# A change to a kernel

A Trainium2 kernel in raw Bass. Each change is traced through the code before it is run; then its result is given, and at the end why.

## The inputs

From the reference program:

~~~python
D_MODEL = 1024
BATCH = 1
SEQ = 512
DEPTH = 2
DEC_BATCH = 1
DEC_SEQ = 64
PAST_LEN = 256
CHUNK = 64
EPS = 1e-6
ROPE_THETA = 10000.0
D_FF = 2816
NEG = -1e30
MLP_CHUNK = 128
A_GROUPS = 4
A_GDIM = 64
A_WIDTH = A_GROUPS * A_GDIM
B_HEADS = 8
B_KV_HEADS = 2
B_HEAD_DIM = 64
B_GROUP = B_HEADS // B_KV_HEADS
B_Q = B_HEADS * B_HEAD_DIM
B_KV = B_KV_HEADS * B_HEAD_DIM
WINDOW = 128
C_HEADS = 4
C_Q_LORA = 384
C_KV_LORA = 128
C_NOPE = 64
C_ROPE = 32
C_V = 64
MLA_Q_BLOCK = 128
SPLIT_SIZES = (A_WIDTH, A_WIDTH, B_Q, B_KV, B_KV, C_Q_LORA, C_KV_LORA, C_ROPE)
D_IN = sum(SPLIT_SIZES)
D_MIX = A_WIDTH + B_Q + C_HEADS * C_V
kernel_name = "hymba_chunk_stream_encoder_step"
_drawn_inputs = setup_inputs
def setup_inputs(seed: int = 0) -> dict:
    key = jax.random.key(seed)
    ks = iter(jax.random.split(key, 32))
    def nrm(shape, scale):
        return jax.random.normal(next(ks), shape, jnp.float32) * scale
    def gain(shape):
        return 1.0 + nrm(shape, 0.02)
    swa_c = min(WINDOW, PAST_LEN)
    return {
        "x_prompt": nrm((BATCH, SEQ, D_MODEL), 1.0),
        "x_sample": nrm((DEC_BATCH, DEC_SEQ, D_MODEL), 1.0),
        "cache_swa_k": nrm((DEPTH, DEC_BATCH, swa_c, B_KV_HEADS, B_HEAD_DIM), 1.0),
        "cache_swa_v": nrm((DEPTH, DEC_BATCH, swa_c, B_KV_HEADS, B_HEAD_DIM), 1.0),
        "cache_mla_ckv": nrm((DEPTH, DEC_BATCH, PAST_LEN, C_KV_LORA), 1.0),
        "cache_mla_kpe": nrm((DEPTH, DEC_BATCH, PAST_LEN, C_ROPE), 1.0),
        "norm_ffn1": gain((DEPTH, D_MODEL)),
        "w1_gate": nrm((DEPTH, D_MODEL, D_FF), D_MODEL ** -0.5),
        "w1_up": nrm((DEPTH, D_MODEL, D_FF), D_MODEL ** -0.5),
        "w1_down": nrm((DEPTH, D_FF, D_MODEL), D_FF ** -0.5),
        "norm_mix": gain((DEPTH, D_MODEL)),
        "w_in": nrm((DEPTH, D_MODEL, D_IN), D_MODEL ** -0.5),
        "cm_w_s": nrm((DEPTH, A_GROUPS, MLP_CHUNK, MLP_CHUNK), MLP_CHUNK ** -0.5),
        "cm_b": 1.0 + nrm((DEPTH, A_GROUPS, MLP_CHUNK), 0.1),
        "swa_sink": nrm((DEPTH, B_HEADS), 0.5),
        "mla_norm_q": gain((DEPTH, C_Q_LORA)),
        "mla_w_uq": nrm((DEPTH, C_Q_LORA, C_HEADS * (C_NOPE + C_ROPE)), C_Q_LORA ** -0.5),
        "mla_w_uk": nrm((DEPTH, C_HEADS, C_KV_LORA, C_NOPE), C_KV_LORA ** -0.5),
        "mla_w_uv": nrm((DEPTH, C_HEADS, C_KV_LORA, C_V), C_KV_LORA ** -0.5),
        "mla_norm_kv": gain((DEPTH, C_KV_LORA)),
        "w_out": nrm((DEPTH, D_MIX, D_MODEL), D_MIX ** -0.5),
        "norm_ffn2": gain((DEPTH, D_MODEL)),
        "w2_gate": nrm((DEPTH, D_MODEL, D_FF), D_MODEL ** -0.5),
        "w2_up": nrm((DEPTH, D_MODEL, D_FF), D_MODEL ** -0.5),
        "w2_down": nrm((DEPTH, D_FF, D_MODEL), D_FF ** -0.5),
        "norm_final": gain((D_MODEL,)),
    }
def setup_inputs(seed=0):
    import zlib
    import numpy as np
    out = dict(_drawn_inputs(seed))
    spreads = {}
    factors = {'norm_ffn1': 4.591,
     'swa_sink': 64.0,
     'mla_norm_q': 8.0,
     'mla_norm_kv': 2.875,
     'norm_ffn2': 5.832,
     'norm_final': 7.832,
     'cache_swa_k': 4.142,
     'cache_swa_v': 3.46,
     'cache_mla_ckv': 6.667,
     'cache_mla_kpe': 8.0,
     'cm_b': 4.206}
    for name, (base, spread) in spreads.items():
        noise = np.random.default_rng([zlib.crc32(name.encode()), seed]).standard_normal(out[name].shape)
        drawn = base * np.exp(spread * noise) if base else spread * noise
        out[name] = __import__('jax').numpy.asarray(drawn.astype(out[name].dtype))
    for name, factor in factors.items():
        out[name] = (out[name] * factor).astype(out[name].dtype)
    return out
~~~

## The kernel

This version passes the check below. Parts that the changes do not touch are left out, as marked.

~~~python
from contextlib import ExitStack
import concourse.bass as bass
import numpy as np
from concourse import mybir
F32 = mybir.dt.float32
F32R = mybir.dt.float32r
ACT = mybir.ActivationFunctionType
ALU = mybir.AluOpType
AX_X = mybir.AxisListType.X
P = 128
D_MODEL, D_FF, DEPTH = 1024, 2816, 2
SEQ, DEC = 512, 64
NT = SEQ + DEC
HALF = NT // 2
KD = D_MODEL // P
# ... lines 16 to 30 left out
TILES = [(t * P, min(P, NT - t * P)) for t in range(5)]
# ... lines 32 to 44 left out
KP = KD // 2
PHASE = 7 * SETS
A11, A12, S1, S2, S3, S4, A22 = range(7)
B11, B21, B22, T1, T2, T3, T4 = range(7)
ALONE, FIRST, SECOND, THIRD = range(4)
# ... lines 50 to 52 left out
PRODUCTS = {A11: (B11, ALONE, None), A12: (B21, FIRST, 0), S1: (T1, SECOND, 0), S2: (T2, FIRST, 1),
            S3: (T3, SECOND, 1), S4: (B22, THIRD, 0), A22: (T4, THIRD, 1)}
C11, C12, C21, C22, U2, U4, U3, P1 = range(8)
def is_plain(layer, w):
    return w == 1 or layer == 0
def plain_before(layer, w):
    return layer + w
def set_number(layer, w, i, b):
    return layer * (2 * SETS) + (w * SETS + b) + 2 * i
# ... lines 62 to 89 left out
MIX = [t.partition("@")[0] for t in PLAN]
# ... lines 91 to 96 left out
    t0, nq = TILES[i]
# ... lines 98 to 101 left out
    t0, nq = TILES[i]
# ... lines 103 to 139 left out
for slots in (SLOT_ENDS, SLOT_STARTS):
    order = [slots[s] for s in MIX if s in slots]
# ... lines 142 to 205 left out
G_FFN1, G_MIX, G_FFN2, G_Q, G_KV = 0, 24, 40, 56, 62
N_GAINS = 64
def build(nc, a, outs):
    ctx = ExitStack()
    with ctx:
# ... lines 211 to 214 left out
        U = NT * 4
# ... lines 216 to 228 left out
        rms = sb("rms", [P, NT])
        sq_sum = sb("sq_sum", [P, NT])
        sq_tmp = sb("sq_tmp", [P, NT])
        ident = sb("ident", [P, P])
        root_tok = sb("root_tok", [P, 5])
        rot64 = sb("rot64", [P, P])
        rep32 = sb("rep32", [C_ROPE, P])
        mean_d = sb("mean_d", [P, P])
        gains = sb("gains", [P, N_GAINS])
        eps = sb("eps", [P, 1])
# ... lines 239 to 260 left out
        set_raw = [at("set_raw0", [P, KP, 2, 2 * P], F32, raw0), at("set_raw1", [P, KP, 2, 2 * P], F32, act0 + 40 * U)]
        ch = at("chunk_high", [P, 8, KP, P], F32R, high0)
        cl = at("chunk_low", [P, 8, KP, P], F32R, low0)
# ... lines 264 to 324 left out
        x_tok = at("x_tok", [P, 5, D_MODEL], F32, act0)
        g_rows = at("gain_rows", [N_GAINS, P], F32, act0 + 5 * D_MODEL * 4)
        y_tok = at("y_tok", [P, 5, D_MODEL], F32, act0)
        ps = [ctx.enter_context(nc.psum_tensor(f"pair{p}", [P, 2, 512], F32)) for p in range(4)]
        def halves(p):
            return ps[p][:, :, 0:HALF]
        def two(t):
            return t.rearrange("p (a n) -> p a n", a=2)
        def flat(p):
            return ps[p][:, :, :].rearrange("p a n -> p (a n)")
        def sem(name):
            return ctx.enter_context(nc.semaphore(name))
        waits_passed = sem("waits_passed")
# ... lines 338 to 344 stand in the diff
        sq_made, sq_added = sem("sq_made"), sem("sq_added")
        sum_done, root_done, rms_ready = sem("sum_done"), sem("root_done"), sem("rms_ready")
        g_scaled, silu_done, prod_ready = sem("g_scaled"), sem("silu_done"), sem("prod_ready")
        set_in = [sem(f"set_in{b}") for b in range(2)]
        chunk_high, chunk_sum, chunk_used = sem("chunk_high"), sem("chunk_sum"), sem("chunk_used")
        low_by_dve, low_by_pool = sem("low_by_dve"), sem("low_by_pool")
        left_made, out_made = sem("left_made"), sem("out_made")
        b12_high, b12_ready = sem("b12_high"), sem("b12_ready")
        t_even, t_odd, t_sum = sem("t_even"), sem("t_odd"), sem("t_sum")
        t_high = [sem(f"t_high{n}") for n in range(4)]
        t_ready = [sem(f"t_ready{n}") for n in range(7)]
        fh_ready, f_ready = sem("hidden_high_ready"), sem("hidden_ready")
        c_part_done = sem("c_part_done")
        cleared = sem("sq_sum_cleared")
# ... lines 359 to 367 stand in the diff
            eng.wait_ge(slot_used, layer * SLOTS + ahead + (RING + s + 1))
        def pe_did(eng, layer, name):
            if name in SLOT_ENDS:
# ... lines 371 to 380 left out
        N_MIX_IN = MIX_IN_FIRST + 16 * 3
        N_STORES = 9
        block = ctx.enter_context(nc.Block())
# ... lines 384 to 389 stand in the diff
                sp.dma_start(g_rows[row:row + src.shape[0], :], src).then_inc(gain_rows_in, 16)
            sp.dma_start(g_rows[2 * KD:3 * KD, :], a["norm_final"].rearrange("(m p) -> m p", p=P)).then_inc(gain_rows_in, 16)
            sp.dma_start(mean_d[:, :], a["const"][3]).then_inc(consts_in, 16)
            sp.dma_start(rot64[:, :], a["const"][1]).then_inc(consts_in, 16)
            sp.dma_start(rep32[:, :], a["const"][4, 0:C_ROPE]).then_inc(consts_in, 16)
            def into(s, layer, ahead, pairs):
                sp.wait_ge(low_ready, layer * SLOTS + ahead + (s + 1))
                stand_alone(sp)
                assert len(pairs) == slot_dmas(s)
                for dst, src in pairs:
                    sp.dma_start(dst, src).then_inc(raw_loaded[s % RAW], 16)
            def tiles(s, n, k0=0):
                return raw[s % RAW][:, k0 * P:(k0 + n) * P].rearrange("p (k c) -> p k c", c=P)
            def gate_up(layer, w, w_up, w_gate):
                def load(i, b):
                    cols = slice(i * 2 * P, (i + 1) * 2 * P) if isinstance(i, int) else bass.ds(i * (2 * P), 2 * P)
                    src = (w_up, w_gate)[b][layer].rearrange("(k p) n -> p k n", p=P)[:, :, cols]
                    stand_alone(sp)
# ... lines 408 to 419 stand in the diff
                load(0, 1)
                for b in range(2):
                    if is_plain(layer, w):
                        sp.wait_ge(low_by_pool, 2 * set_number(layer, w, 0, b) + 2)
                    else:
                        sp.wait_ge(low_by_dve, 5 * set_number(layer, w, 0, b) + 5)
                        sp.wait_ge(low_by_pool, 2 * set_number(layer, w, 0, b) + 2)
                    load(1, b)
                with sp.Fori(2, MP) as i:
                    for b in range(2):
                        sp.wait_ge(low_by_dve, 5 * set_number(layer, w, i, b) - 5)
                        sp.wait_ge(low_by_pool, 2 * set_number(layer, w, i, b) - 2)
                        load(i, b)
                sp.wait_ge(low_by_dve, 5 * set_number(layer, w, MP - 1, 1))
                sp.wait_ge(low_by_pool, 2 * set_number(layer, w, MP - 1, 1))
# ... lines 435 to 534 left out
            for t, (t0, n) in enumerate(TILES):
                sp.wait_ge(y_left, t + 1)
                sp.wait_ge(y_right, t + 1)
                dst = outs[0][0, t0:t0 + n, :] if t < 4 else outs[1][0]
                sp.dma_start(dst, y_tok[0:n, t, :]).then_inc(y_stored, 16)
            sp.wait_ge(mix_stored, 16 * N_STORES * DEPTH)
            sp.wait_ge(y_stored, 16 * len(TILES))
        @block.gpsimd
        def _(pool):
            pool.sem_inc(low_ready, RAW)
            low_of = lambda r, n: dict(out=wl[r % RING][:, 0:n], in0=raw[r % RAW][:, 0:n],
                                       in1=wh[r % RING][:, 0:n].bitcast(F32), op=ALU.subtract)
            def low(layer, s, ahead):
                pool.wait_ge(high_ready, layer * SLOTS + ahead + (s + 1))
                nc.gpsimd.tensor_tensor(**low_of(s, slot_size(s))).then_inc(low_ready, 1)
            def chunk_lows(q, b):
                for j in (A11, A12):
# ... lines 552 to 559 stand in the diff
                    nc.gpsimd.tensor_tensor(out=cl[:, js], in0=src, in1=ch[:, js].bitcast(F32), op=ALU.subtract).then_inc(low_by_pool, 1)
# ... lines 561 to 567 stand in the diff
                pool.wait_ge(low_ready, layer * SLOTS + (d + RAW + RING))
                for s in range(RING, 3 * KD):
                    low(layer, d + s, 0)
            for layer in range(DEPTH):
# ... lines 572 to 576 left out
        def _(act):
            def high(layer, s, ahead=0):
# ... lines 579 to 581 left out
                nc.scalar.activation(wh[s % RING][:, 0:n], raw[s % RAW][:, 0:n], ACT.Copy).then_inc(high_ready, 1)
# ... lines 583 to 595 left out
            def even(ph, p, count, gain_col):
# ... lines 597 to 599 left out
                nc.scalar.activation(tr[p // 2][:, p % 2, 0, B11, :], tf[p // 2][:, p % 2, 1, B11, :], ACT.Copy).then_inc(t_high[0], 1)
            def even_combined(ph, p):
                act.wait_ge(t_sum, ph * (4 * KP) + (4 * p + 1))
                nc.scalar.activation(tr[p // 2][:, p % 2, 0, T1, :], tf[p // 2][:, p % 2, 1, T1, :], ACT.Copy).then_inc(t_high[2], 1)
            def odd(ph, p, count, gain_col):
                act.wait_ge(h_ready, count + (2 * p + 2))
                nc.scalar.activation(tf[p // 2][:, p % 2, 1, B21:T1, :], two(h[:, 2 * p + 1, :]), ACT.Copy, scale=gain_at(gain_col + 2 * p + 1)).then_inc(t_odd, 1)
                act.wait_ge(t_odd, ph * KP + (p + 1))
                nc.scalar.activation(tr[p // 2][:, p % 2, 0, B21:T1, :], tf[p // 2][:, p % 2, 1, B21:T1, :], ACT.Copy).then_inc(t_high[1], 1)
            def combined(ph, p):
                act.wait_ge(t_sum, ph * (4 * KP) + (4 * p + 4))
                nc.scalar.activation(tr[p // 2][:, p % 2, 0, T2:, :], tf[p // 2][:, p % 2, 1, T2:, :], ACT.Copy).then_inc(t_high[3], 1)
            def chunk(q, b, j):
                if j in (A11, A12, A22):
                    act.wait_ge(set_in[b], 8 * q + (16 - 8 * b))
                    src = set_raw[b][:, :, int(j != A11), P:] if j == A22 else set_raw[b][:, :, int(j != A11), 0:P]
                else:
                    act.wait_ge(chunk_sum, 4 * q + (j - S1 + 1))
# ... lines 618 to 627 stand in the diff
                    c = 2 * i + (ph * KF + n)
                    act.wait_ge(g_scaled, c + 1)
                    g = acc[1][:, 2 * n:2 * n + 2, :]
                    nc.scalar.activation(g, g, ACT.Silu).then_inc(silu_done, 1)
                def during(i, b):
                    q = set_number(layer, w, i, b)
                    opens = isinstance(i, int) and i == 0
                    last = isinstance(i, int) and i == MP - 1 and b == 1
# ... lines 636 to 641 left out
                    nc.scalar.activation(acc[b][:, P1, :], ps[ALONE][:, b, 0:HALF], ACT.Copy).then_inc(left_made, 1)
# ... lines 643 to 658 left out
                    if b == 0 and not opens:
                        silu(i - 1, 0)
                        silu(i - 1, 1)
                    done(A12)
                    chunk(q + 1, 1 - b, A12)
                    if opens and b == 0:
# ... lines 665 to 672 stand in the diff
                                (lambda r: slot_done(act, layer, CC - 2 + r)) if w else (lambda r: None))
                    during(1, 0)
                    during(1, 1)
# ... lines 676 to 678 left out
                with act.Fori(2 if is_plain(layer, w) else 1, MP - 1) as i:
# ... lines 680 to 683 left out
            def split_hidden(ph, k):
                act.wait_ge(prod_ready, ph * KF + (k + 1))
                stand_alone(act)
                nc.scalar.activation(fh[:, k, :], hid[:, k, :], ACT.Copy).then_inc(fh_ready, 1)
# ... lines 688 to 700 left out
            def down_to_gate_up(layer):
                count, ph, gain_col = updates(layer, 2), 2 * layer + 2, layer * KD + (G_FFN1 + KD)
# ... lines 703 to 739 left out
            def opening(ph, q, count, gain_col, ahead, free):
                for p in range(KP):
                    act.wait_ge(h_ready, count + (2 * p + 1))
                    for half, (dst, signal) in enumerate(((tr[p // 2][:, p % 2, 0, B11, :], t_high[0]), (b12[:, p, 0, :], b12_high))):
                        nc.scalar.activation(dst, h[:, 2 * p, half * HALF:(half + 1) * HALF], ACT.Copy, scale=gain_at(gain_col + 2 * p)).then_inc(signal, 1)
                    ahead(2 * p)
                    act.wait_ge(h_ready, count + (2 * p + 2))
                    nc.scalar.activation(tr[p // 2][:, p % 2, 0, B21:T1, :], two(h[:, 2 * p + 1, :]), ACT.Copy, scale=gain_at(gain_col + 2 * p + 1)).then_inc(t_high[1], 1)
                    ahead(2 * p + 1)
                    if p in (1, 2):
                        free(p - 1)
                        plain_chunks(q, 0, p - 1)
                for m in range(KD):
                    square(m, count)
# ... lines 754 to 786 left out
            def mixing(layer):
# ... lines 788 to 800 left out
                for step in MIX:
# ... lines 802 to 813 left out
                    if kind == "z":
# ... lines 815 to 818 left out
                        else:
                            c = int(arg[2:])
                            dst = sq_tmp if c == 0 else sq_sum
# ... lines 822 to 835 left out
                    elif kind == "sumq":
                        dve_did(act, layer, "sumx.1")
                        for n, (src, width) in enumerate(((squares_tok, C_KV), (ps[p][:, 0, 0:5], C_Q))):
                            emit(nc.scalar.activation(roots[:, 5 * n:5 * n + 4], src[:, 0:4], ACT.Sqrt, bias=eps[:, 0:1],
                                                      scale=D_MODEL / width), f"{step}.{2 * n}")
                            emit(nc.scalar.activation(roots[0:DEC, 5 * n + 4:5 * n + 5], src[0:DEC, 4:5], ACT.Sqrt, bias=eps[0:DEC, 0:1],
                                                      scale=D_MODEL / width), f"{step}.{2 * n + 1}")
# ... lines 843 to 862 left out
                    elif kind == "ql":
                        pair, half = arg // 2, arg % 2
                        copy(qlT[:, 2 * pair:2 * pair + 2, half * HALF:(half + 1) * HALF], halves(p), f"{step}.0")
                    elif kind == "S":
                        i, jj, t0, nq, keys = swa_unit(arg)
                        W = sum(n for _, n in keys)
                        first = len(vector_ops(step)) - 7
# ... lines 870 to 875 left out
                    elif kind == "MS":
                        i, pair, t0, nq, keys = mla_unit(arg)
# ... lines 878 to 883 left out
                    elif kind in ("T", "MT"):
                        i, _, t0, nq, keys = (swa_unit if kind == "T" else mla_unit)(arg)
                        dst = probsT[buffer_of(step)]
# ... lines 887 to 890 left out
                        else:
                            full = len(keys) - 1
                            src = flat(p)[:, 0:full * w].rearrange("p (k c) -> p k c", k=full)[:, :, 0:used]
                            copy(dst[:, 0:full * w].rearrange("p (k c) -> p k c", k=full)[:, :, 0:used], src, f"{step}.0")
                            copy(dst[0:DEC, full * w:full * w + used], flat(p)[0:DEC, full * w:full * w + used], f"{step}.1")
                    elif kind == "O":
                        i, jj, t0, nq, keys = swa_unit(arg)
                        copy(mh[:, 2 + 2 * jj:4 + 2 * jj, t0:t0 + nq], ps[p][:, 0, 0:2 * nq].rearrange("p (j n) -> p j n", j=2), f"{step}.0")
                    elif kind == "vc":
                        if arg == 0:
                            copy(vc_tok[:, 0:4, :], flat(p).rearrange("p (t c) -> p t c", t=4), "vc:0.0")
                        else:
                            copy(vc_tok[:, 4:6, :], ps[p][:, 0, :].rearrange("p (t c) -> p t c", t=2), "vc:1.0")
                            copy(vc_tok[0:DEC, 6, :], ps[p][0:DEC, 1, 0:C_HEADS * C_V], "vc:1.1")
                    elif kind == "MO":
# ... lines 906 to 923 stand in the diff
            act.wait_ge(const_made, 3)
            opening(0, 0, 0, 0, ahead_of_first, lambda r: None)
            for layer in range(DEPTH):
# ... lines 927 to 930 left out
                opening(2 * layer + 1, set_number(layer, 1, 0, 0), updates(layer, 1), layer * KD + G_FFN2,
# ... lines 932 to 934 left out
            act.wait_ge(sum_done, 4 * DEPTH + 1)
            nc.scalar.activation(root_tok[:, 0:4], ps[3][:, 0, 0:4], ACT.Sqrt, bias=eps[:, 0:1]).then_inc(root_done, 1)
            nc.scalar.activation(root_tok[0:DEC, 4:5], ps[3][0:DEC, 0, 4:5], ACT.Sqrt, bias=eps[0:DEC, 0:1]).then_inc(root_done, 1)
            act.wait_ge(y_scale, 1)
            for t, (t0, n) in enumerate(TILES):
                act.wait_ge(y_done, t + 1)
                nc.scalar.activation(y_tok[0:n, t, 0:512], ps[t % 4][0:n, 0, :], ACT.Copy, scale=root_tok[0:n, t:t + 1]).then_inc(y_left, 1)
        @block.tensor
        def _(pe):
# ... lines 944 to 965 left out
            def gate_up(layer, w, x_count):
                ph = 2 * layer + w
                def one_set(i, b):
                    q = set_number(layer, w, i, b)
                    opens = isinstance(i, int) and i == 0
                    first = opens and b == 0
                    after_plain = isinstance(i, int) and i == 1 and b == 0
                    for j in range(7):
                        t, pair, half = PRODUCTS[j]
                        if j in (A11, A12):
                            pe.wait_ge(low_by_pool, 2 * q + {A11: 1, A12: 2}[j])
                        else:
                            pe.wait_ge(low_by_dve, 5 * q + {S1: 1, S2: 2, S3: 3, S4: 4, A22: 5}[j])
                        if opens and (b == 0 and j in (A11, A12, S1, S4)):
# ... lines 980 to 985 stand in the diff
                            pe.wait_ge(root_done, 2 * ph + 2)
                        if not first and j in (A12, S1, S4):
                            pe.wait_ge(out_made, 4 * q - 4 + {A12: 1, S1: 3, S4: 4}[j])
                        out = ps[pair][:, b if pair == ALONE else half, 0:HALF]
                        for p in range(KP):
                            if first or after_plain:
                                pe.wait_ge(t_ready[B21 if t == B22 else t], ph * KP + (p + 1))
                            for n, (c, x) in enumerate(((ch, 0), (ch, 1), (cl, 0))):
# ... lines 994 to 1025 stand in the diff
                    pe.wait_ge(sq_made, x_count + KD)
                    pe.wait_ge(h_ready, x_count + KD)
                    for n, src in enumerate(squares):
                        for half in range(2):
                            mm = nc.tensor.matmul(ps[3][:, half, 0:HALF], mean_d[:, :], src[:, half * HALF:(half + 1) * HALF],
                                                  start=n == 0, stop=n == KD - 1)
                    mm.then_inc(sum_done, 2)
# ... lines 1033 to 1070 left out
            def mixing(layer):
                s = ZIN
                for step in MIX:
# ... lines 1074 to 1105 left out
                    elif kind == "rkv":
                        for t, (t0, n) in enumerate(TILES):
                            dst = ps[p][:, 0, t * P:(t + 1) * P] if t < 4 else ps[p][:, 1, 0:n]
# ... lines 1109 to 1131 left out
                    elif kind in ("tv", "tckv", "tkpe", "tva"):
# ... lines 1133 to 1135 left out
                        for t, (t0, n) in enumerate(TILES):
                            dst = ps[p][0:n, 0, t * rows:(t + 1) * rows] if t < 4 else ps[p][0:n, 1, 0:rows]
# ... lines 1138 to 1141 left out
                    elif kind == "a":
                        for t, (_, n) in enumerate(TILES):
                            for g in (2 * arg, 2 * arg + 1):
                                r = 64 * (g % 2)
                                c = slice(g * A_GDIM, (g + 1) * A_GDIM)
                                dst = ps[p][r:r + 64, 0, t * P:(t + 1) * P] if t < 4 else ps[p][r:r + 64, 1, 0:n]
# ... lines 1148 to 1153 left out
                    elif kind == "ql":
                        pair, half = arg // 2, arg % 2
# ... lines 1156 to 1159 left out
                    elif kind == "S":
                        i, jj, t0, nq, keys = swa_unit(arg)
# ... lines 1162 to 1170 left out
                    elif kind == "MS":
                        i, pair, t0, nq, keys = mla_unit(arg)
# ... lines 1173 to 1183 left out
                    elif kind in ("T", "MT"):
                        i, _, t0, nq, keys = (swa_unit if kind == "T" else mla_unit)(arg)
# ... lines 1186 to 1192 left out
                    elif kind == "O":
                        i, jj, t0, nq, keys = swa_unit(arg)
# ... lines 1195 to 1206 left out
                    elif kind == "MO":
                        i, pair, t0, nq, keys = mla_unit(arg)
# ... lines 1209 to 1220 left out
            def c_part(layer):
                for m in range(KD):
# ... lines 1223 to 1229 left out
                        dve_did(pe, layer, max((f"MO:{n}.0" for n in range(UNITS)), key=DVE_STEPS.index))
                    if m >= 4:
                        pe.wait_ge(h_ready, updates(layer, 1) + (m - 3))
# ... lines 1233 to 1238 stand in the diff
                    pe.wait_ge(gain_rows_in, 6 * 16)
                    nc.tensor.transpose(ps[3][:, 1, 0:N_GAINS], g_rows[:, :], ident[0:N_GAINS, 0:N_GAINS]).then_inc(gains_T, 1)
                if m == 3:
                    pe.wait_ge(gains_ready, 1)
# ... lines 1243 to 1250 stand in the diff
            pe.wait_ge(consts_in, 3 * 16)
            for layer in range(DEPTH):
                gate_up(layer, 0, updates(layer, -1))
# ... lines 1254 to 1260 left out
            def y_chunk(t, m):
                t0, n = TILES[t]
                dst = ps[t % 4][0:n, m // 4, (m % 4) * P:(m % 4 + 1) * P]
                return nc.tensor.matmul(dst, h[:, m, t0:t0 + n], diag[:, m, :], start=True, stop=True)
            for t in range(3):
                pe.wait_ge(h_ready, last - 3 + t)
                if t == 0:
                    pe.wait_ge(h_ready, last - 1)
# ... lines 1269 to 1287 left out
        def _(dve):
# ... lines 1289 to 1315 left out
            def make_rms(roots, count):
                dve.wait_ge(root_done, 2 * roots + 2)
                nc.vector.reciprocal(rms[:, :], rms[:, :]).then_inc(rms_ready, 1)
                dve.wait_ge(rms_ready, count + 1)
            def block(b, k, m):
                return set_raw[b][:, :, k, m * P:(m + 1) * P]
            def combine(q, b, j):
                dve.wait_ge(set_in[b], 8 * q + (16 - 8 * b))
                if j == S1:
                    ins = nc.vector.tensor_tensor(cf[:, S1], block(b, 0, 1), block(b, 1, 1), ALU.add)
                elif j == S2:
                    dve.wait_ge(chunk_sum, 4 * q + 1)
                    ins = nc.vector.tensor_tensor(cf[:, S2], cf[:, S1], block(b, 0, 0), ALU.subtract)
                elif j == S3:
                    ins = nc.vector.tensor_tensor(cf[:, S3], block(b, 0, 1), block(b, 0, 0), ALU.subtract)
                else:
                    dve.wait_ge(chunk_sum, 4 * q + 2)
                    ins = nc.vector.tensor_tensor(cf[:, S4], block(b, 1, 0), cf[:, S2], ALU.subtract)
# ... lines 1334 to 1357 left out
            def t_low(ph, p, t):
                part = slice(t, t + (2 if t == B21 else 1))
# ... lines 1360 to 1367 left out
            def gate_up(layer, w, base_slot):
# ... lines 1369 to 1391 left out
                def during(i, b):
                    q = set_number(layer, w, i, b)
                    opens = isinstance(i, int) and i == 0
                    first = opens and b == 0
# ... lines 1396 to 1411 left out
                    else:
                        done(S1)
                        combine(q + 1, 1 - b, S1)
# ... lines 1415 to 1421 stand in the diff
                        dve.wait_ge(out_made, 4 * q - 4)
                    first_sums(q, b)
                    if not last:
                        combine(q + 1, 1 - b, S2)
                        chunk_low(q + 1, 1 - b, S1)
# ... lines 1427 to 1453 left out
                def plain_tiles():
                    q, gain_col, count = set_number(layer, w, 0, 0), layer * KD + (G_FFN1, G_FFN2)[w], updates(layer, (-1, 1)[w])
# ... lines 1456 to 1470 left out
                    for n in range(2):
                        dve.wait_ge(chunk_used, 7 * q + (10, 14)[n])
                        nc.vector.tensor_tensor(acc[1][:, 2 * n:2 * n + 2, :], halves(2 + n), two(rms[:, :]), ALU.mult).then_inc(g_scaled, 1)
                        if n == 0:
                            combine(q + 2, 0, S3)
                            combine(q + 2, 0, S4)
                            chunk_low(q + 2, 0, S2)
                            chunk_low(q + 2, 0, S3)
                            chunk_low(q + 2, 0, S4)
                        else:
                            chunk_low(q + 2, 0, A22)
                if is_plain(layer, w):
                    plain_tiles()
                    during(1, 0)
                    during(1, 1)
# ... lines 1486 to 1491 stand in the diff
                during(MP - 1, 0)
                during(MP - 1, 1)
            def low_for_pool(layer, s):
                dve.wait_ge(high_ready, layer * SLOTS + (s + 1))
                n = slot_size(s)
                nc.vector.tensor_tensor(wl[s % RING][:, 0:n], raw[s % RAW][:, 0:n], wh[s % RING][:, 0:n].bitcast(F32), ALU.subtract).then_inc(low_ready, 1)
# ... lines 1498 to 1502 left out
            def hidden_low(ph, k):
                dve.wait_ge(prod_ready, ph * KF + (k + 1))
                dve.wait_ge(fh_ready, ph * KF + (DOWN_ORDER.index(k) + 1))
                nc.vector.tensor_tensor(fl[:, k, :], hid[:, k, :], fh[:, k, :].bitcast(F32), ALU.subtract).then_inc(f_ready, 1)
# ... lines 1507 to 1514 left out
            def down_to_gate_up(layer):
                count, ph, gain_col = updates(layer, 2), 2 * layer + 2, layer * KD + (G_FFN1 + KD)
# ... lines 1517 to 1519 left out
                for m in range(KD):
# ... lines 1521 to 1547 left out
                    if m == KD - 1 and more:
# ... lines 1549 to 1553 left out
                        combine(q, 0, S4)
# ... lines 1555 to 1557 left out
                        chunk_low(q, 0, S4)
                        t_low(ph, 3, T4)
                        chunk_low(q, 0, A22)
                    add_square(count + m, 2 * KD * layer + KD + m)
# ... lines 1562 to 1568 stand in the diff
                def lows(m):
                    p, g, n = m // 2, m // 4, m // 2 % 2
                    if m % 2:
                        dve.wait_ge(t_high[1], ph * KP + (p + 1))
                        low(tr[g][:, n, 1, B21:T1, :], two(h[:, m, :]), m, tr[g][:, n, 0, B21:T1, :], t_ready[B21])
                    else:
                        dve.wait_ge(t_high[0], ph * KP + (p + 1))
                        low(tr[g][:, n, 1, B11, :], h[:, m, 0:HALF], m, tr[g][:, n, 0, B11, :], t_ready[B11])
                        dve.wait_ge(b12_high, b12_before * KP + (p + 1))
                        low(b12[:, p, 1, :], h[:, m, HALF:], m, b12[:, p, 0, :], b12_ready)
                for m in range(KD):
# ... lines 1580 to 1585 stand in the diff
                def emit(ins, name):
                    assert DVE_STEPS[emitted[0]] == name, (DVE_STEPS[emitted[0]], name)
                    emitted[0] += 1
                    ins.then_inc(dve_step, 1)
# ... lines 1590 to 1599 left out
                for step in MIX:
# ... lines 1601 to 1609 left out
                    if kind == "z":
# ... lines 1611 to 1614 left out
                        dst = {"k": zs[0], "v": vT, "q0": zs[1], "q1": zs[0], "q2": zs[1], "q3": zs[0], "va0": zs[1],
# ... lines 1616 to 1650 left out
                    elif kind == "rot":
                        src = {"k": zs[0], "q0": zs[1], "q1": zs[0], "q2": zs[1], "q3": zs[0], "kpe": kpe_rep, "qp": zs[1]}[arg]
                        dst = {"k": kT, "q0": qT[0], "q1": qT[1], "q2": qT[2], "q3": qT[3], "kpe": kpeT, "qp": qpT}[arg]
# ... lines 1654 to 1680 left out
                    elif kind in ("S", "MS"):
                        swa = kind == "S"
                        i, jj, t0, nq, keys = (swa_unit if swa else mla_unit)(arg)
# ... lines 1684 to 1725 left out
                    elif kind == "O":
                        i, jj, t0, nq, keys = swa_unit(arg)
                        js = slice(2 + 2 * jj, 4 + 2 * jj)
                        adid(f"{step}.0")
                        emit(nc.vector.tensor_tensor(ml[:, js, t0:t0 + nq], ps[p][:, 0, 0:2 * nq].rearrange("p (j n) -> p j n", j=2),
                                                     mh[:, js, t0:t0 + nq].bitcast(F32), ALU.subtract), names[0])
                    elif kind == "MO":
                        i, pair, t0, nq, keys = mla_unit(arg)
                        adid(f"{step}.0")
                        emit(nc.vector.tensor_tensor(ml[:, 6 + pair, t0:t0 + nq], ps[p][:, 0, 0:nq],
                                                     mh[:, 6 + pair, t0:t0 + nq].bitcast(F32), ALU.subtract), names[0])
# ... lines 1737 to 1739 left out
            nc.vector.memset(eps[:, :], EPS).then_inc(const_made, 1)
            nc.vector.memset(sq_sum[:, :], 0.0).then_inc(const_made, 1)
            nc.vector.memset(root_tok[:, :], 1.0).then_inc(const_made, 1)
# ... lines 1743 to 1752 stand in the diff
                mixing(layer)
                clear_sum(3 * layer + 1)
                def mixed(m):
                    if m == 0:
                        dve_did(dve, layer, DVE_STEPS[-1])
                    if m % 4 == 3:
                        slot_done(dve, layer, CC + m // 4)
# ... lines 1760 to 1766 stand in the diff
            nc.vector.reciprocal(root_tok[:, :], root_tok[:, :]).then_inc(y_scale, 1)
            dve.wait_ge(y_scale, 1)
            for t, (t0, n) in enumerate(TILES):
                dve.wait_ge(y_done, t + 1)
                nc.vector.tensor_scalar(y_tok[0:n, t, 512:1024], ps[t % 4][0:n, 1, :], root_tok[0:n, t:t + 1], None, ALU.mult).then_inc(y_right, 1)
_INS = ["x_prompt", "x_sample", "cache_swa_k", "cache_swa_v", "cache_mla_ckv", "cache_mla_kpe",
# ... lines 1773 to 1775 left out
_OUTS = [(1, SEQ, D_MODEL), (1, DEC, D_MODEL),
         (DEPTH, 1, WINDOW, B_KV_HEADS, B_DIM), (DEPTH, 1, WINDOW, B_KV_HEADS, B_DIM),
         (DEPTH, 1, SEQ, C_KV), (DEPTH, 1, SEQ, C_ROPE),
         (DEPTH, 1, DEC, B_KV_HEADS, B_DIM), (DEPTH, 1, DEC, B_KV_HEADS, B_DIM),
         (DEPTH, 1, DEC, C_KV), (DEPTH, 1, DEC, C_ROPE), (DEPTH, 1, DEC, A_WIDTH)]
def matrices():
    out = np.zeros((5, P, P), np.float32)
    out[0] = np.eye(P)
    for n, d in ((1, B_DIM), (2, C_ROPE)):
        for m in range(P):
            first = m % d < d // 2
# ... lines 1787 to 1790 left out
def rope_tables():
    pos = np.concatenate([np.arange(SEQ), PAST + np.arange(DEC)]).astype(np.float32)
    out = []
    for d in (B_DIM, C_ROPE):
        half = d // 2
# ... lines 1796 to 1800 left out
def kernel(**inputs):
# ... lines 1802 to 1813 left out
    outs = [nc.dram_tensor(f"out_{i}_dram", shape, _mybir.dt.float32, kind="ExternalOutput").ap()
# ... lines 1815 to 1818 left out
~~~

## The check

Each version is built for the chip and then run in the instruction-level simulator with its race detector on. The run must end, and the outputs must be finite and agree with the reference within bounds. A version can fail by a data race, a semaphore race, a deadlock, NaN or inf, wrong values, a read of memory that it has not written, or a refusal by the build. The simulator fills memory that was never written with NaN and refuses most reads of bytes that still belong to an earlier tile.

## Change 1, to the kernel above

~~~diff
--- before.py
+++ after.py
@@ -338,7 +338,8 @@
         raw_loaded = [sem(f"raw_loaded{r}") for r in range(RAW)]
         high_ready, low_ready, slot_used = sem("high_ready"), sem("low_ready"), sem("slot_used")
         ident_in, consts_in, gain_rows_in = sem("ident_in"), sem("consts_in"), sem("gain_rows_in")
-        x_in = [sem(f"x_in{f}") for f in range(2)]
+        x_in = [sem(f"x_in{f}") for f in range(4)]
+        x_sample_in = sem("x_sample_in")
         const_made, gains_T, gains_ready = sem("const_made"), sem("gains_transposed"), sem("gains_ready")
         xT_done = sem("xT_done")
         h_ready, xh_ready, x_ready = sem("h_ready"), sem("xh_ready"), sem("x_ready")
@@ -359,9 +360,10 @@
         pe_step, act_step, dve_step = sem("pe_step"), sem("act_step"), sem("dve_step")
         mix_in, table_in, mix_stored = sem("mix_in"), sem("table_in"), sem("mix_stored")
         y_done, y_stored, y_scale = sem("y_done"), sem("y_stored"), sem("y_scale")
+        spread_made, rms_spread, scale_made = sem("spread_made"), sem("rms_spread"), sem("scale_made")
         diag_made, out_scaled = sem("diag_made"), sem("out_scaled")
         y_left, y_right = sem("y_left"), sem("y_right")
-        h_part = sem("h_sample_part")
+        h_by_act, first_low = sem("h_by_act"), sem("first_low")
         def stand_alone(eng):
             eng.sem_inc(waits_passed, 1)
         def slot_done(eng, layer, s, ahead=0):
@@ -384,6 +386,7 @@
         @block.sync
         def _(sp):
             sp.dma_start(ident[:, :], a["const"][0]).then_inc(ident_in, 16)
+            sp.dma_start(x_tok[0:DEC, 4, :], a["x_sample"][0]).then_inc(x_sample_in, 16)
             for row, name in ((0, "norm_ffn1"), (G_MIX, "norm_mix"), (G_FFN2, "norm_ffn2"),
                               (G_Q, "mla_norm_q"), (G_KV, "mla_norm_kv")):
                 src = a[name].rearrange("l (m p) -> (l m) p", p=P)
@@ -408,12 +411,12 @@
                     sp.dma_start(set_raw[b][:, :, :, :].rearrange("p q e c -> p (q e) c"), src).then_inc(set_in[b], 16)
                 sp.wait_ge(low_ready, layer * SLOTS + ((F1D, F2D)[w] + RAW))
                 if layer == 0 and w == 0:
-                    sp.wait_ge(x_in[0], 32)
+                    sp.wait_ge(x_in[2], 16)
                 load(0, 0)
                 if w == 0:
                     sp.wait_ge(slot_used, layer * SLOTS + RING)
                     if layer == 0:
-                        sp.wait_ge(xT_done, KD)
+                        sp.wait_ge(x_in[3], 16)
                 else:
                     sp.wait_ge(h_ready, updates(layer, 1) + 1)
                     sp.wait_ge(mix_stored, (layer + 1) * (16 * N_STORES))
@@ -552,8 +555,13 @@
                     pool.wait_ge(chunk_high, 7 * q + (j + 1))
                     nc.gpsimd.tensor_tensor(out=cl[:, j], in0=set_raw[b][:, :, int(j == A12), 0:P], in1=ch[:, j].bitcast(F32),
                                             op=ALU.subtract).then_inc(low_by_pool, 1)
-            def plain_lows(q, b):
+            def plain_lows(layer, w, b):
+                q = set_number(layer, w, 0, b)
                 for n in range(2):
+                    if b == 0 and n == 0:
+                        pool.wait_ge(first_low, layer + w + 1)
+                        pool.sem_inc(low_by_pool, 1)
+                        continue
                     pool.wait_ge(chunk_high, 7 * q + (3, 7)[n])
                     js = slice(4 * b + 2 * n, 4 * b + 2 * n + 2)
                     src = set_raw[b][:, :, :, n * P:(n + 1) * P].rearrange("p q e c -> p e q c")
@@ -561,7 +569,7 @@
             def ffn(layer, w, d):
                 if is_plain(layer, w):
                     for b in range(2):
-                        plain_lows(set_number(layer, w, 0, b), b)
+                        plain_lows(layer, w, b)
                 with pool.Fori(1 if is_plain(layer, w) else 0, MP) as i:
                     for b in range(2):
                         chunk_lows(set_number(layer, w, i, b), b)
@@ -618,10 +626,18 @@
                     src = cf[:, j]
                 nc.scalar.activation(ch[:, j], src, ACT.Copy).then_inc(chunk_high, 1)
             def root(count):
-                for half in range(2):
-                    act.wait_ge(sum_done, 2 * count + (half + 1))
-                    nc.scalar.activation(rms[:, half * HALF:(half + 1) * HALF], ps[ALONE][:, 1, 0:HALF], ACT.Sqrt,
-                                         bias=eps[:, 0:1]).then_inc(root_done, 1)
+                act.wait_ge(sum_done, 2 * count + 2)
+                nc.scalar.activation(root_tok[:, 0:4], ps[ALONE][:, 1, 0:4], ACT.Sqrt, bias=eps[:, 0:1]).then_inc(root_done, 1)
+                nc.scalar.activation(root_tok[0:DEC, 4:5], ps[ALONE][0:DEC, 1, 4:5], ACT.Sqrt, bias=eps[0:DEC, 0:1]).then_inc(root_done, 1)
+            def spread(count):
+                act.wait_ge(rms_ready, count + 1)
+                for t, (t0, n) in enumerate(TILES):
+                    ins = nc.scalar.activation(sq_tmp[0:n, t0:t0 + n], ident[0:n, 0:n], ACT.Copy, scale=root_tok[0:n, t:t + 1])
+                ins.then_inc(spread_made, 1)
+            def keep_scale(part):
+                act.wait_ge(scale_made, part + 1)
+                dst, src = (rms[:, 0:SEQ], ps[ALONE][:, 0, :]) if part == 0 else (rms[:, SEQ:NT], ps[ALONE][:, 0, 0:DEC])
+                nc.scalar.activation(dst, src, ACT.Copy, scale=float(D_MODEL)).then_inc(rms_spread, 1)
             def gate_up(layer, w, base_slot):
                 ph = 2 * layer + w
                 def silu(i, n):
@@ -665,8 +681,14 @@
                         root(ph)
                     for j in (S1, S2, S3, S4):
                         chunk(q + 1, 1 - b, j)
+                        if opens and b == 1 and j == S1:
+                            spread(3 * layer + 2 * w)
+                        if opens and b == 1 and j == S4:
+                            keep_scale(0)
                     done(A22)
                     chunk(q + 1, 1 - b, A22)
+                    if opens and b == 1:
+                        keep_scale(1)
                 if is_plain(layer, w):
                     gain_col = layer * KD + (G_FFN1, G_FFN2)[w]
                     plain_tiles(layer, w, gain_col, updates(layer, (-1, 1)[w]),
@@ -906,18 +928,16 @@
                         i, pair, t0, nq, keys = mla_unit(arg)
                         copy(mh[:, 6 + pair, t0:t0 + nq], ps[p][:, 0, 0:nq], f"{step}.0")
                 assert emitted[0] == len(ACT_STEPS)
-            for f in range(2):
-                c = slice(f * (D_MODEL // 2), (f + 1) * (D_MODEL // 2))
+            for f in range(4):
+                c = slice(f * (D_MODEL // 4), (f + 1) * (D_MODEL // 4))
                 act.dma_start(x_tok[:, 0:4, c], a["x_prompt"][0].rearrange("(t p) d -> p t d", p=P)[:, :, c]).then_inc(x_in[f], 16)
-                act.dma_start(x_tok[0:DEC, 4, c], a["x_sample"][0, :, c]).then_inc(x_in[f], 16)
-            def sample_part(m):
+            def x_copy(m):
                 act.wait_ge(xT_done, m + 1)
-                nc.scalar.activation(h[:, m, SEQ:NT], ps[m % 4][:, 1, 0:DEC], ACT.Copy).then_inc(h_part, 1)
+                nc.scalar.activation(h[:, m, :], flat(m % 4)[:, 0:NT], ACT.Copy).then_inc(h_by_act, 1)
             def ahead_of_first(m):
-                if 2 <= m + 2 < KD:
-                    sample_part(m + 2)
-            sample_part(0)
-            sample_part(1)
+                if m % 2 == 0 and m + 2 < KD:
+                    x_copy(m + 2)
+            x_copy(0)
             act.wait_ge(gains_T, 1)
             nc.scalar.activation(gains[:, :], ps[3][:, 1, 0:N_GAINS], ACT.Copy).then_inc(gains_ready, 1)
             act.wait_ge(gains_ready, 1)
@@ -980,6 +1000,8 @@
                             pe.wait_ge(h_ready, x_count + {A11: 5, A12: 6, S1: 7, S4: 8}[j])
                         if j == A11 and not opens:
                             pe.wait_ge(left_made, q - 1)
+                            if not is_plain(layer, w) and isinstance(i, int) and i == 1 and b == 0:
+                                pe.wait_ge(rms_spread, 2)
                         if after_plain and j in (A12, S1, S4):
                             pe.wait_ge(*{A12: (left_made, q), S1: (g_scaled, ph * KF + 1), S4: (g_scaled, ph * KF + 2)}[j])
                         if j == A11 and opens and b == 1:
@@ -994,32 +1016,45 @@
                                 mm = nc.tensor.matmul(out, c[:, j, p, :], tr[p // 2][:, p % 2, x, t, :], start=p == 0 and n == 0,
                                                       stop=p == KP - 1 and n == 2)
                         mm.then_inc(chunk_used, 1)
-                        if first and j in (S4, A22):
-                            mean_square(int(j == A22))
-                def mean_square(half):
-                    if half == 0:
-                        pe.wait_ge(sq_added, 2 * KD * layer + 1)
+                        if first and j == S4:
+                            mean_square()
+                        if opens and b == 1 and j in (S4, A22):
+                            spread_scale(int(j == A22))
+                def mean_square():
+                    pe.wait_ge(sq_added, 2 * KD * layer + 1)
+                    for t, (t0, n) in enumerate(TILES):
+                        mm = nc.tensor.matmul(ps[ALONE][0:n, 1, t:t + 1], sq_sum[:, t0:t0 + n], mean_d[:, 0:1], start=True, stop=True)
+                    mm.then_inc(sum_done, 2)
+                def spread_scale(part):
+                    if part == 0:
+                        pe.wait_ge(spread_made, 1)
+                        for t0, n in TILES[:4]:
+                            mm = nc.tensor.matmul(ps[ALONE][:, 0, t0:t0 + n], mean_d[:, :], sq_tmp[:, t0:t0 + n], start=True, stop=True)
                     else:
-                        pe.wait_ge(root_done, 2 * ph + 1)
-                    nc.tensor.matmul(ps[ALONE][:, 1, 0:HALF], mean_d[:, :], sq_sum[:, half * HALF:(half + 1) * HALF],
-                                     start=True, stop=True).then_inc(sum_done, 1)
+                        pe.wait_ge(rms_spread, 1)
+                        mm = nc.tensor.matmul(ps[ALONE][:, 0, 0:DEC], mean_d[0:DEC, :], sq_tmp[0:DEC, SEQ:NT], start=True, stop=True)
+                    mm.then_inc(scale_made, 1)
                 def plain_tile(b, n):
                     q = set_number(layer, w, 0, b)
                     pe.wait_ge(h_ready, x_count + (5 + 2 * b + n))
-                    pe.wait_ge(low_by_pool, 2 * q + (n + 1))
+                    if b == 0 and n == 0:
+                        pe.wait_ge(first_low, plain_before(layer, w) + 1)
+                    else:
+                        pe.wait_ge(low_by_pool, 2 * q + (n + 1))
                     if b == 1 and n == 1:
                         pe.wait_ge(root_done, 2 * ph + 2)
-                    for e in range(2):
-                        j = 4 * b + 2 * n + e
-                        for p in range(KP):
-                            if b == 0 and n == 0:
+                    arrival = b == 0 and n == 0
+                    order = [(e, p) for p in range(KP) for e in range(2)] if arrival else [(e, p) for e in range(2) for p in range(KP)]
+                    for at_k, (e, p) in enumerate(order):
+                            j = 4 * b + 2 * n + e
+                            if arrival:
                                 for signal, count in ((t_ready[B21], ph * KP),) if e else ((t_ready[B11], ph * KP), (b12_ready, plain_before(layer, w) * KP)):
                                     pe.wait_ge(signal, count + (p + 1))
                             for k, (c, x) in enumerate(((ch, 0), (ch, 1), (cl, 0))):
                                 for half in range(2):
                                     src = tr[p // 2][:, p % 2, x, B21 + half, :] if e else b12[:, p, x, :] if half else tr[p // 2][:, p % 2, x, B11, :]
                                     mm = nc.tensor.matmul(ps[2 * b + n][:, half, 0:HALF], c[:, j, p, :], src,
-                                                          start=e == 0 and p == 0 and k == 0, stop=e == 1 and p == KP - 1 and k == 2)
+                                                          start=at_k == 0 and k == 0, stop=at_k == KD - 1 and k == 2)
                     mm.then_inc(chunk_used, (3, 4)[n])
                 if is_plain(layer, w):
                     plain_tile(0, 0)
@@ -1233,6 +1268,9 @@
                     tiles = [(*tile_w(s, 4 * k + c), mh[:, 6 + k, :], ml[:, 6 + k, :]) for k in range(2)]
                     mm = product(m % 4, tiles)
                     mm.then_inc(slot_used if c == 3 else c_part_done, 1)
+            pe.wait_ge(const_made, 2)
+            for n in range(3):
+                nc.tensor.matmul(ps[0][:, 0, 0:HALF], sq_sum[:, 0:P], sq_sum[:, 0:HALF], start=True, stop=True)
             pe.wait_ge(ident_in, 16)
             for m in range(KD):
                 if m == 2:
@@ -1243,8 +1281,10 @@
                 if m >= 4:
                     pe.wait_ge(h_ready, m - 3)
                 for t, (t0, n) in enumerate(TILES):
-                    if t == 0 and m % (KD // 2) == 0:
-                        pe.wait_ge(x_in[m // (KD // 2)], 32)
+                    if t == 0 and m % 2 == 0:
+                        pe.wait_ge(x_in[m // 2], 16)
+                    if t == 4 and m == 0:
+                        pe.wait_ge(x_sample_in, 16)
                     dst = ps[m % 4][:, 0, t * P:(t + 1) * P] if t < 4 else ps[m % 4][:, 1, 0:n]
                     mm = nc.tensor.transpose(dst, x_tok[0:n, t, m * P:(m + 1) * P], ident[0:n, 0:n])
                 mm.then_inc(xT_done, 1)
@@ -1415,7 +1455,8 @@
                     if finish:
                         tile_out(i - 1, 0)
                     if b == 1 and opens:
-                        make_rms(ph, 3 * layer + 2 * w)
+                        dve.wait_ge(root_done, 2 * ph + 2)
+                        nc.vector.reciprocal(root_tok[:, :], root_tok[:, :]).then_inc(rms_ready, 1)
                     done(S2)
                     if not opens:
                         dve.wait_ge(prod_ready, 2 * i + (ph * KF - (1 if finish else 0)))
@@ -1486,6 +1527,7 @@
                 else:
                     during(0, 0)
                     during(0, 1)
+                    dve.wait_ge(rms_spread, 2)
                 with dve.Fori(2 if is_plain(layer, w) else 1, MP - 1) as i:
                     for b in range(2):
                         during(i, b)
@@ -1562,7 +1604,7 @@
                     if m == 0 and not more:
                         for n in range(KD):
                             nc.vector.tensor_scalar(diag[:, n, :], ident[:, :], gain_of(gain_col + n), None, ALU.mult).then_inc(diag_made, 1)
-            def opening(ph, b12_before, gain_col, arrive):
+            def opening(ph, q, b12_before, gain_col, arrive):
                 def low(out, x, m, high, signal):
                     nc.vector.scalar_tensor_tensor(out=out, in0=x, scalar=gain_of(gain_col + m), in1=high.bitcast(F32),
                                                    op0=ALU.mult, op1=ALU.subtract).then_inc(signal, 1)
@@ -1580,6 +1622,10 @@
                     arrive(m)
                     if m:
                         lows(m - 1)
+                    if m == KD - 3:
+                        dve.wait_ge(chunk_high, 7 * q + 3)
+                        src = set_raw[0][:, :, :, 0:P].rearrange("p q e c -> p e q c")
+                        nc.vector.tensor_tensor(cl[:, 0:2], src, ch[:, 0:2].bitcast(F32), ALU.subtract).then_inc(first_low, 1)
                 lows(KD - 1)
             def mixing(layer):
                 emitted = [0]
@@ -1743,10 +1789,15 @@
             dve.sem_inc(sq_added, 1)
             dve.wait_ge(const_made, 3)
             def arrive(m):
-                dve.wait_ge(xT_done, m + 1)
-                dve.wait_ge(h_part, m + 1)
-                nc.vector.tensor_copy(h[:, m, 0:SEQ], ps[m % 4][:, 0, :]).then_inc(h_ready, 1)
-            opening(0, 0, 0, arrive)
+                if m % 2 == 0:
+                    dve.wait_ge(h_by_act, m // 2 + 1)
+                    if m:
+                        dve.wait_ge(h_ready, m)
+                    dve.sem_inc(h_ready, 1)
+                else:
+                    dve.wait_ge(xT_done, m + 1)
+                    nc.vector.tensor_copy(h[:, m, :], flat(m % 4)[:, 0:NT]).then_inc(h_ready, 1)
+            opening(0, 0, 0, 0, arrive)
             for layer in range(DEPTH):
                 gate_up(layer, 0, F1D)
                 down_to_mixing(layer)
@@ -1760,7 +1811,7 @@
                     else:
                         dve.wait_ge(c_part_done, layer * (KD - 2) + (m - m // 4 + 1))
                     add_out(m, m % 4, 1.0)
-                opening(2 * layer + 1, plain_before(layer, 1), layer * KD + G_FFN2, mixed)
+                opening(2 * layer + 1, set_number(layer, 1, 0, 0), plain_before(layer, 1), layer * KD + G_FFN2, mixed)
                 gate_up(layer, 1, F2D)
                 down_to_gate_up(layer)
             dve.wait_ge(root_done, 4 * DEPTH + 2)
~~~

### Trace

**Step 1. The hunks.**
- 338: `x_in` grows to four, `x_sample_in` is new.
- 359: `spread_made`, `rms_spread`, `scale_made`, `h_by_act`, `first_low` are new; `h_part` goes.
- 384/408: `x_sample` is one SP DMA; `load(0,0)` waits `x_in[2]` 16, `load(0,1)` waits `x_in[3]` 16 instead of `xT_done`.
- 552/561: Pool skips the low of chunks 0:2 and relays `first_low` into `low_by_pool`.
- 618/665: ACT `root` writes `root_tok`; `spread` writes `sq_tmp`; `keep_scale` writes `rms`.
- 906: input DMAs by quarter; ACT copies even `h` tiles.
- 980/994: PE `mean_square`, `spread_scale`, loop order of tile (0,0), waits.
- 1233/1243: three warm-up matmuls, input waits.
- 1415/1486: DVE reciprocal on `root_tok`, wait `rms_spread` 2.
- 1562/1580/1743/1760: DVE computes `cl[:, 0:2]`; `arrive` splits by parity.

**Step 2. Input arrival.** Quarter f covers columns 256f to 256f+255, so tiles m=2f and 2f+1. PE waits `x_in[m // 2]` 16 at even m, one DMA of 16 per semaphore. The sample rows wait `x_sample_in` 16 at m=0, t=4. Every transpose read is covered.

**Step 3. Can SP now overwrite `x_tok`?** `x_tok` takes 5·1024·4 = 20480 bytes from `act0`. `set_raw1` starts at `act0 + 40 * U`, U = 576·4 = 2304, so 92160 bytes on. `g_rows` ends at 20992. They are disjoint, so the lost `xT_done` wait protected none of them. `set_raw0` at `raw0` was already loaded before the transposes ended.

**Step 4. Handshake of `h`.** ACT runs x_copy(0), then 2, 4, 6 from `ahead_of_first` at m=0, 2, 4. DVE at m=0 waits `h_by_act` 1, then `sem_inc`. At m=1 it waits `xT_done` 2 and copies. At m=2 it waits `h_by_act` 2 and `h_ready` 2 before the sequencer increment, so that increment cannot overtake the copy of m=1. At m=6 it waits 4 and 6; x_copy(6) is the fourth. ACT needs `h_ready` 1 before x_copy(2); that needs only x_copy(0). x_copy(4) needs PE m=4, which needs `h_ready` 1; x_copy(6) needs PE m=6 at `h_ready` 3, already passed by p=1. No cycle.

**Step 5. Bytes and banks of those copies.** `flat(m % 4)[:, 0:NT]` spans columns 0:512 of bank 0 and 0:64 of bank 1, exactly where the five transposes land. The Trainium skill's "Advanced Engine Details and Errata" allows one instruction to read several PSUM banks. PE reuse at m waits `h_ready` m-3, meaning tile m-4 is copied. The gain transpose in `ps[3]` bank 1 is still guarded by `gains_ready` at m=3.

**Step 6. Warm-up matmuls.** They read `sq_sum` after `const_made` 2, the second memset, in DVE's strict FIFO order. Output goes to `ps[0]` bank 0, where PE itself writes next; nobody reads the zeros. A later DVE write of `sq_sum` follows a wait on `xT_done`, so the reads are over.

**Step 7. `first_low`.** DVE at m=5 waits `chunk_high` 7q+3. Does this close a cycle? ACT issues `plain_chunks(q, 0, 0)` at p=1, after tiles 2 and 3. DVE's `lows(4)`, just before, already needs `t_high[0]` of p=2, which ACT issues after those chunks. The new wait therefore adds no dependency. Counts: `plain_before` gives 0, 1, 2 for phases (0,0), (0,1), (1,1); Pool waits `layer + w + 1`, the same 1, 2, 3.
The source rearranged to [P,2,4,128] matches `cl[:, 0:2]`, both in SBUF, with the pattern of the Pool form. PE tile (0,0) waits `first_low`, and tile (0,1) waits `low_by_pool` 2q+2.

**Step 8. Is Pool's `sem_inc(low_by_pool, 1)` a semaphore race?** It runs on the sequencer, so earlier Pool increments must have landed. In the next phase `first_low` follows PE's finished earlier products, of which A11 and A12 waited `low_by_pool`. SP refills `set_raw[0]` only at 2q+2, which includes the relay after DVE's read. That closes the refill too.

**Step 9. Tile (0,0) order.** Eight (e,p) pairs, p outermost. Start is at `at_k == 0 and k == 0`, once per half, one bank each; stop at `KD - 1` = 7. All products share one accumulation per bank, so the order changes only rounding.

**Step 10. How often does the new scale path run?** `opens` needs i=0 in `during`/`one_set`; plain phases start at 1. Only layer 1, w=0 is not plain. The absolute counts `spread_made` 1, `scale_made` 1 and 2, and `rms_spread` 1 and 2 hold for this single use.

**Step 11. Values.** `mean_square` gives the mean per token in `ps[0]` bank 1, columns 0:5; ACT reads 0:4 on all partitions and column 4 on 64, all written. `root_tok` rows 64:128 of column 4 stay 1.0. `scale=D_MODEL / width` elsewhere shows `mean_d` is 1/1024; the diagonal through it gives r/1024, and `scale=float(D_MODEL)` restores r exactly. `spread` fills every `sq_tmp` byte PE reads: 128×512, and 64×64 with `mean_d[0:DEC, :]`. `ident` reached ACT's order through `xT_done`.

**Step 12. Order of the path.** PE's set (0,1) A11 overwrites bank 1 only after `root_done` 2ph+2. ACT chunk S1, then `spread` waits `rms_ready` 4, made by DVE before `done(S2)`. PE finishes S4, waits `spread_made`, writes bank 0. The old P1 content of bank 0 was copied earlier on ACT's queue. ACT's `keep_scale(0)` after chunk S4 needs S4's product, already issued. PE issues A22, then waits `rms_spread` 1; ACT's `done(A22)` and `keep_scale(1)` follow. PE's set (1,0) A11 waits `rms_spread` 2 before reusing bank 0. No cycle, no collision.
Old `sq_tmp` and `sq_sum` uses end before `sq_added` 17. Sum and root increments stay 2 each.

**Step 13. Does DVE read `rms` inside `during(0, 1)`?** The removed reciprocal made `rms` valid from there; now it is valid only at `rms_spread` 2, after that call. `silu(i - 1, ...)` under `not opens` and `tile_out(i - 1, 0)` put scaling of tile 0 into i=1. DVE lines 1427 to 1453 are left out, so an earlier use cannot be excluded by text.

**Step 14. Final use of `root_tok`.** The closing Sqrt overwrites it on ACT's queue after `spread` read it; DVE's closing reciprocal waits `root_done` 4·2+2.

**Step 15. Weighing.** No printed line yields a fault. The riskiest new access is `keep_scale` writing `rms` against DVE's first read, closed by `dve.wait_ge(rms_spread, 2)` before the loop. The forecast is a pass.

Verdict before the run: it passes the check (chance of passing: 85 in 100).

### Result

The version passed the check. It also gave the right result on a Trainium2 chip.

## Why change 1 passed

A near version failed with a semaphore race:

~~~text
SemaphoreRace: DVE (I-14911) increments semaphore 118:h_ready from 2 to 3 and is not ordered after PE (I-3882)'s wait for it >= 2, which can be met by DVE (I-14905) (incremented it to 2) and also by this update: on hardware the wait may pass after either.
~~~

From that version to this one:

~~~diff
--- before.py
+++ after.py
@@ -1792,4 +1792,6 @@
                 if m % 2 == 0:
                     dve.wait_ge(h_by_act, m // 2 + 1)
+                    if m:
+                        dve.wait_ge(h_ready, m)
                     dve.sem_inc(h_ready, 1)
                 else:
~~~

The place most likely to break was `h_ready`. DVE still copies odd tiles, with `.then_inc(h_ready, 1)` on the copy, but for even tiles it only relays ACT's copy through `dve.sem_inc(h_ready, 1)`. That is a sequencer instruction, and the PSUM skill page states that the sequencer waits for prior instructions to be dispatched, not to complete.

At m=2, `h_by_act` 2 says only that ACT copied tiles 0 and 2. DVE's copy of tile 1 may still be running. PE at m=5 waits `pe.wait_ge(h_ready, m - 3)`, so 2, before transposing into `ps[1]`, which held tile 1. If the relay landed first, PE could overwrite tile 1 during its copy.

The near version lacked `dve.wait_ge(h_ready, m)`. Its message names DVE's step from 2 to 3 (I-14911), PE's wait for at least 2 (I-3882) and the step to 2 (I-14905). These are likely the m=2 relay, the m=5 wait and the m=1 copy.

Here DVE waits for 2, 4 and 6 before the relays at m=2, 4 and 6, so each odd copy has completed and counted first. The rule drawn from the message is that an increment which a wait does not count, but by which the wait can also be met, must be ordered after that wait or after the increments that it counts, together with the skill page's dispatch rule.

The trace in hindsight. Step 4 decided it: the relay "cannot overtake the copy of m=1".

Step 12 rests in part on unprinted lines: the `rms_spread` 2 wait on PE fires only if set (1,0) is traced with `i` a Python integer, and PE's set loop is left out. Step 3 places `raw0` without its printed value. Step 13 states its gap at the omitted DVE lines.

The pass shows that the simulator found no early read of `rms` and no overwrite of `ps[0]` bank 0 in that run. The chip run gave the right result, which alone does not prove every ordering.

To carry over. When a copy is split between two engines and one relays the other's completion by a bare `sem_inc` on a shared counter, check that the relay first waits for that engine's own earlier counted copy to complete, or is ordered after every wait that counts that copy.
